# A change to a kernel

A Trainium2 kernel in Tile for eight cores. Each change is traced through the code before it is run; then its result is given, and at the end why.

## The inputs

From the reference program:

~~~python
D_MODEL = 1024
BATCH = 1
SEQ = 512
DEPTH = 2
NORM_EPS = 1e-6
NEG_INF = -1e30
Q_BLOCK = 128
PLE_DIM = 256
D_FF = 2816
MLA_NOPE = 64
MLA_ROPE = 32
MLA_V = 64
MLA_HEADS = D_MODEL // MLA_V
MLA_Q_LORA = 384
MLA_KV_LORA = 256
ROPE_THETA = 10000.0
SWA_HEAD_DIM = 64
SWA_HEADS = D_MODEL // SWA_HEAD_DIM
SWA_KV_HEADS = 4
WINDOW = 128
DIFF_HEAD_DIM = 64
DIFF_HEADS = D_MODEL // (2 * DIFF_HEAD_DIM)
REL_BUCKETS = 32
REL_MAX_DIST = 128
IN_WIDTHS = (MLA_Q_LORA, MLA_KV_LORA, MLA_ROPE,
             SWA_HEADS * SWA_HEAD_DIM, SWA_KV_HEADS * SWA_HEAD_DIM, SWA_KV_HEADS * SWA_HEAD_DIM,
             DIFF_HEADS * 2 * DIFF_HEAD_DIM, DIFF_HEADS * 2 * DIFF_HEAD_DIM, DIFF_HEADS * 2 * DIFF_HEAD_DIM,
             D_MODEL, D_MODEL, D_MODEL)
IN_WIDTH = sum(IN_WIDTHS)
IN_SPLITS = tuple(int(v) for v in np.cumsum(IN_WIDTHS)[:-1])
kernel_name = 'hybrid_gated_mla_swa_diff_encoder'
~~~

The reference program's inputs, by name, type and shape, before any split over the cores:

~~~text
x: bfloat16 [1, 512, 1024]
p: bfloat16 [2, 1, 512, 256]
ffn1_norm: bfloat16 [2, 1024]
ffn1_w_gate: bfloat16 [2, 1024, 2816]
ffn1_w_up: bfloat16 [2, 1024, 2816]
ffn1_w_down: bfloat16 [2, 2816, 1024]
mix_norm: bfloat16 [2, 1024]
w_in: bfloat16 [2, 1024, 8352]
mla_q_norm: bfloat16 [2, 384]
mla_w_uq: bfloat16 [2, 384, 1536]
mla_kv_norm: bfloat16 [2, 256]
mla_w_ukv: bfloat16 [2, 256, 2048]
swa_sink: bfloat16 [2, 16]
diff_lambda_q1: bfloat16 [2, 64]
diff_lambda_k1: bfloat16 [2, 64]
diff_lambda_q2: bfloat16 [2, 64]
diff_lambda_k2: bfloat16 [2, 64]
diff_subln: bfloat16 [2, 128]
rel_table: bfloat16 [32, 24]
w_out: bfloat16 [2, 1024, 1024]
ffn2_norm: bfloat16 [2, 1024]
ffn2_w_gate: bfloat16 [2, 1024, 2816]
ffn2_w_up: bfloat16 [2, 1024, 2816]
ffn2_w_down: bfloat16 [2, 2816, 1024]
ple_norm: bfloat16 [2, 1024]
ple_w_gate: bfloat16 [2, 1024, 1024]
ple_w_proj: bfloat16 [2, 256, 1024]
final_norm: bfloat16 [1024]
~~~

## The kernel

This version passes the check below. Parts that the changes do not touch are left out, as marked.

~~~python
import math
import numpy as np
import ml_dtypes
import concourse.bass as bass
from concourse import mybir
A = mybir.AluOpType
AF = mybir.ActivationFunctionType
BF = mybir.dt.bfloat16
F32 = mybir.dt.float32
HF = mybir.dt.float16
I32 = mybir.dt.int32
AX = mybir.AxisListType.X
RG = [list(range(8))]
EPS = 1e-6
FW = (128, 128, 96)
# ... lines 16 to 27 left out
def _consts():
    c = {}
    ident = np.eye(128, dtype=np.float32)
# ... lines 31 to 47 left out
    ss = np.concatenate([-sin, sin], 0)
    c["csk"] = np.stack([np.tile(cc, (4, 1)), np.tile(ss, (4, 1))], 1).astype(np.float32).copy()
# ... lines 50 to 55 left out
def kernel(tc, ins, outs):
    nc = tc.nc
    out = outs[0]
    V, S, T, G = nc.vector, nc.scalar, nc.tensor, nc.gpsimd
    dma = nc.sync.dma_start
    pid = nc.partition_id()
    C = _consts()
    dr = {k: nc.inline_tensor(v, name=f"c_{k}") for k, v in C.items()}
    with (
        tc.tile_pool(name="const", bufs=1) as cp,
        tc.tile_pool(name="wff", bufs=2) as wfp,
        tc.tile_pool(name="wmix", bufs=1) as wmp,
        tc.tile_pool(name="st", bufs=1) as stp,
        tc.tile_pool(name="ex", bufs=2) as exp_,
# ... lines 70 to 104 stand in the diff
            p = big()
            T.matmul(p[:, 0:82], grow[0:82, :], ident[0:82, 0:82], start=True, stop=True)
            V.tensor_copy(out=gains[:].rearrange("p a b -> p (a b)"), in_=p[:, 0:72])
            g5p = p[:, 72:82].rearrange("p (l k) -> p l k", l=2)
            V.tensor_scalar(g5[:, :, 0:3], g5p[:, :, 0:3], math.sqrt(384.0), None, A.mult)
            V.tensor_scalar(g5[:, :, 3:5], g5p[:, :, 3:5], 16.0, None, A.mult)
# ... lines 111 to 118 stand in the diff
        def ldk(out, in_, step):
# ... lines 120 to 139 stand in the diff
        flip = cp.tile([128, 128], BF, name="flip")
        csq = cp.tile([128, 2, 512], F32, name="csq")
        pt = cp.tile([64, 2, 256], BF, name="pt")
        sinkb = cp.tile([128, 2, 2], BF, name="sinkb")
# ... lines 144 to 165 stand in the diff
            w["wc"] = wc = wmp.tile([128, 8, 672], BF, name="wc")
            ldk(wc[:], src[:, :, 0:672], 2)
            w["wh"] = wh = wmp.tile([128, 8, 4, 128], BF, name="wh")
            w["wv"] = wv = wmp.tile([128, 8, 192], BF, name="wv")
            w["wg"] = wg = wmp.tile([128, 8, 3, 128], BF, name="wgt")
# ... lines 171 to 205 stand in the diff
            return wo
        def load_ple(l):
            w = {}
            w["pg"] = pg = wmp.tile([128, 8, 1024], BF, name="pg", tag="w16")
            ldk(pg[:], ins["ple_w_gate"][l].rearrange("(k p) f -> p k f", p=128), 1)
            w["pp"] = pp = wmp.tile([128, 2, 1024], BF, name="pp")
            ldk(pp[:], ins["ple_w_proj"][l].rearrange("(k p) f -> p k f", p=128), 1)
# ... lines 213 to 223 stand in the diff
            t = pool.tile(shape, F32, name=f"t{nm}")
            V.tensor_scalar(yi[:].bitcast(I32), x[:].bitcast(I32), 1, -1, A.logical_shift_right, A.bitwise_xor)
            V.tensor_scalar_add_int(y[:].bitcast(I32), yi[:].bitcast(I32), 0x5F3759DF + 1)
            for _ in range(2):
                V.tensor_tensor(t[:], y[:], y[:], A.mult)
                V.scalar_tensor_tensor(t[:], t[:], -0.5, x[:], A.mult, A.mult)
                V.scalar_tensor_tensor(y[:], t[:], 1.5, y[:], A.add, A.mult)
            return y
        def bc(ap2, n):
            return ap2.unsqueeze(2).to_broadcast([ap2.shape[0], ap2.shape[1], n])
        def norm(ch, gi, dt=HF):
            sq = wk.tile([128, 8, 32], BF, name="sq")
            S.activation(sq[:], h[ch][:], AF.Square)
            ms = small()
# ... lines 238 to 244 stand in the diff
            u = wk.tile([128, 8, 32], dt, name="u")
            V.tensor_tensor(u[:], hg[:], r[:].unsqueeze(1).to_broadcast([128, 8, 32]), A.mult)
            return u
        def xchg(dst, src, ch, **kw):
            reducing = "reduce" in kw
            with tc.collective(replica_groups=RG, shared_outs=[dst], shared_ins=[src] if reducing else [],
                               sems=1, stream=ch) as cc:
                (s,) = cc.sems
                n = cc.remote_dma_broadcast_einops(dst, src, remote_sem=s, **kw)
                cc.wait_inc(s, n, acquire=[dst], acquire_for_writing=[src] if reducing else [])
        def gather_u(u, ch):
# ... lines 256 to 262 stand in the diff
                p = big()
                for k in range(8):
# ... lines 265 to 275 stand in the diff
                for i in range(2):
                    for j, fw in enumerate(FW):
                        n = 2 * n2 + i
                        T.matmul(p[:, 256 * i:256 * i + 256], wd[0:fw, j, 128 * n:128 * n + 128], hm[0:fw, j, :],
                                 start=(j == 0), stop=(j == 2))
# ... lines 281 to 318 stand in the diff
            V.memset(e5[:, 1, :], 256 * EPS)
# ... lines 320 to 326 stand in the diff
            V.tensor_reduce(sm[:], pr[:], AX, A.add)
            S.activation(sm[:], sm[:], AF.Exp)
            V.tensor_tensor(nlam[:], sm[:, 2:4], sm[:, 0:2], A.subtract)
            for l in range(2):
                li = 0.8 - 0.6 * math.exp(-0.3 * l)
                V.tensor_scalar(nlam[:, l:l + 1], nlam[:, l:l + 1], -li, None, A.add)
                V.tensor_scalar(sub[:, l], slb[:, l], 0.5 * (1.0 - li), None, A.mult)
            gs["sub"], gs["nlam"] = sub, nlam
            sink = cp.tile([128, 2, 2], F32, name="sink")
            V.tensor_copy(out=sink[:], in_=sinkb[:])
            nsink = cp.tile([128, 2, 2], F32, name="nsink")
# ... lines 338 to 350 stand in the diff
            pc3 = pc[:].rearrange("p (s t) -> p s t", t=32)
            for s in range(7):
                lt = wc[:, :, 128 * s:128 * s + 128] if s < 5 else wkr[:, :, s - 5, :]
                for k in range(8):
                    T.matmul(pc3[:, s, :], lt[:, k, :], u[:, k, :], start=(k == 0), stop=(k == 7))
# ... lines 356 to 375 left out
            Cg = exp_.tile([128, 8, 6, 32], HF, name="Cg")
            xchg(Cg[:], co[:], 2 + ch, repeat="R p k f -> S p R k f")
            return Cg
        def mix_alloc():
            m = {}
            m["qb"] = m1.tile([128, 512], HF, name="qb")
            m["kb"] = m1.tile([128, 512], HF, name="kb")
            m["qc"] = m1.tile([128, 512], HF, name="qc")
            m["kc"] = m1.tile([128, 512], HF, name="kc")
            m["vv"] = m1.tile([128, 4, 192], HF, name="vv")
            m["tg"] = m1.tile([128, 4, 3, 128], HF, name="tg")
            m["qa"] = m1.tile([128, 2, 512], HF, name="qa")
            m["ka"] = m1.tile([128, 2, 512], HF, name="ka")
            m["va"] = m1.tile([128, 4, 128], HF, name="va")
            return m
# ... lines 391 to 397 stand in the diff
                for i, s in enumerate(pair):
                    for k in range(8):
                        T.matmul(p[:, 256 * i:256 * i + 256], wh[:, k, s, :], U2[:, k, :], start=(k == 0), stop=(k == 7))
                for i, s in enumerate(pair):
                    src = p[:, 256 * i:256 * i + 256]
                    if i == 0:
                        S.activation(m["qb" if s == 0 else "qc"][:, sl], src, AF.Copy, scale=0.125)
                    else:
                        V.tensor_copy(out=m["kb" if s == 1 else "kc"][:, sl], in_=src)
            p = big()
            for tt in range(2):
                for k in range(8):
                    T.matmul(p[:, 192 * tt:192 * tt + 192], U2[:, k, 128 * tt:128 * tt + 128], wv[:, k, :],
                             start=(k == 0), stop=(k == 7))
            S.activation(m["vv"][:, 2 * ch:2 * ch + 2, 0:64], p[:, 0:384].rearrange("p (a b) -> p a b", a=2)[:, :, 0:64],
# ... lines 413 to 418 stand in the diff
                for k in range(8):
                    T.matmul(p[:, 0:384], U2[:, k, 128 * tt:128 * tt + 128], w["wg"][:, k].rearrange("p a b -> p (a b)"),
                             start=(k == 0), stop=(k == 7))
                S.activation(m["tg"][:, tok].rearrange("p a b -> p (a b)"), p[:, 0:384], AF.Tanh, scale=0.5)
                V.tensor_scalar(m["tg"][:, tok, 0:2, :], m["tg"][:, tok, 0:2, :], 1.0, None, A.add)
                V.scalar_tensor_tensor(m["tg"][:, tok, 2, :], m["tg"][:, tok, 2, :], 1.0, gs["sub"][:, l], A.add, A.mult)
        def mix_mla(l, ch, Cg, w, m):
            sl = slice(256 * ch, 256 * ch + 256)
            p = big()
            for hh in range(2):
                for i in range(3):
                    T.matmul(p[:, 256 * hh:256 * hh + 256], w["uq"][:, i, 128 * hh:128 * hh + 128], Cg[:, :, i, :],
                             start=(i == 0), stop=(i == 2))
            V.tensor_tensor(m["qa"][:, :, sl], p[:].rearrange("p (a b) -> p a b", a=2), csq[:, :, sl], A.mult)
            p = big()
            for i in range(2):
                T.matmul(p[:, 0:256], w["uk"][:, i].rearrange("p a b -> p (a b)"), Cg[:, :, 3 + i, :],
                         start=(i == 0), stop=(i == 1))
            S.activation(m["ka"][0:64, 0, sl], p[0:64, 0:256], AF.Copy)
            S.activation(m["ka"][64:128, 1, sl], p[64:128, 0:256], AF.Copy)
            v8 = lambda ap: ap.rearrange("p (r t) -> p r t", r=8)
            V.tensor_copy(out=v8(m["ka"][64:128, 0, sl]), in_=Cg[64:128, :, 5, :])
            V.tensor_copy(out=v8(m["ka"][0:64, 1, sl]), in_=Cg[0:64, :, 5, :])
            cT = wk2.tile([128, 2, 256], HF, name="cT")
            V.tensor_copy(out=cT[:].rearrange("p k (r t) -> p r k t", r=8), in_=Cg[:, :, 3:5, :])
            for tt in range(2):
                for i in range(2):
                    T.matmul(p[:, 256 + 128 * tt:384 + 128 * tt], cT[:, i, 128 * tt:128 * tt + 128],
                             w["uv"][:, i].rearrange("p a b -> p (a b)"), start=(i == 0), stop=(i == 1))
            S.activation(m["va"][:, 2 * ch:2 * ch + 2, :], p[:, 256:512].rearrange("p (a b) -> p a b", a=2), AF.Copy, scale=0.5)
        def attn(l, ch, m, gs):
# ... lines 450 to 457 stand in the diff
                for q in range(2):
                    for hh in range(2):
                        yield ("b", q, hh)
                    for c in range(2):
# ... lines 462 to 465 left out
            def s0(u):
                kind, q, i = u
                qt = 2 * ch + q
# ... lines 469 to 475 stand in the diff
                elif kind == "c":
                    T.matmul(p[:], m["qc"][hs, qs], m["kc"][hs, :], start=True, stop=True)
                else:
                    T.matmul(p[:], m["qa"][:, i, qs], m["ka"][:, i, :], start=True, stop=True)
                d["n"] = 128 * (d["k1"] - d["k0"])
                d["c0"] = 128 * d["k0"] - 128 * qt + 384
            def s1(u):
                kind, q, i = u
                d = st[u]
                n, p = d["n"], d["S"]
                nm = wk.tile(f1, F32, name="nm")
                P = d["P"] = wk.tile([128, 512], HF, name="P")
                s = d["s"] = wk.tile(f1, F32, name="s")
                if kind == "a":
# ... lines 490 to 496 stand in the diff
                if kind == "b":
                    es = d["es"] = wk.tile(f1, F32, name="es")
                    S.activation(es[:], gs["sink"][:, l, i:i + 1], AF.Exp, bias=nm[:])
                S.activation(P[:, 0:n], L[:, 0:n], AF.Exp, bias=nm[:], scale=-1.0, accum_out=s[:])
            def s2(u):
# ... lines 502 to 505 left out
                if kind == "b":
                    V.tensor_tensor(d["s"][:], d["s"][:], d["es"][:], A.add)
                V.reciprocal(r[:], d["s"][:])
                if kind == "c":
                    D = d["D"] = wk.tile([128, 128], HF, name="D")
                    if i == 0:
# ... lines 512 to 523 stand in the diff
                        T.transpose(pt_[:, 128 * b:128 * b + 128], d["P"][:, 128 * b:128 * b + 128], identh[:])
                PT = d["PT"] = wk.tile([128, 4, 128], HF, name="PT")
                o = PT[:, 0:nb, :].rearrange("p a b -> p (a b)")
                if kind == "a" and i == 0:
                    V.tensor_copy(out=o, in_=pt_[:, 0:d["n"]])
                else:
                    S.activation(o, pt_[:, 0:d["n"]], AF.Copy)
            def s3(u):
# ... lines 532 to 534 left out
                if kind == "c":
# ... lines 536 to 539 left out
                    ss = wk.tile(f1, F32, name="ss")
                    junk = wk.tile([128, 128], BF, name="junk")
# ... lines 542 to 550 left out
                for b in range(nb):
                    v = m["va"][:, b, hs] if kind == "a" else m["vv"][:, d["k0"] + b, 0:64]
                    T.matmul(o, d["PT"][:, b, :], v, start=(b == 0), stop=(b == nb - 1))
# ... lines 554 to 560 stand in the diff
                V.tensor_tensor(a[:, 1, :], a[:, 1, :], a[:, 2, :], A.add)
                mt = wk.tile([128, 128], HF, name="mt")
                V.tensor_tensor(mt[:], a[:, 0, :], a[:, 1, :], A.add)
                p = pst.tile([128, 128], HF, name="pmg", tag="pt")
                T.transpose(p[:], mt[:], identh[:])
                S.activation(mg[:, 4 * q:4 * q + 4, :].rearrange("p a b -> p (a b)"), p[:], AF.Copy)
            us = list(units())
# ... lines 568 to 571 left out
            M = exp_.tile([128, 8, 32], HF, name="M")
            xchg(M[:], mg[:], ch, rearrange="R p S f -> S p R f")
            return M
        def wout(ch, M, wo):
            p = big()
            for n in range(8):
                for r in range(8):
                    T.matmul(p[:, 32 * n:32 * n + 32], wo[:, r, 128 * n:128 * n + 128], M[:, r, :], start=(r == 0), stop=(r == 7))
            V.tensor_tensor(h[ch][:], h[ch][:], p[:, 0:256].rearrange("p (a b) -> p a b", a=8), A.add)
        def ple(l, ch, u, w):
            p = big()
            for n in range(8):
                for k in range(8):
                    T.matmul(p[:, 32 * n:32 * n + 32], w["pg"][:, k, 128 * n:128 * n + 128], u[:, k, :], start=(k == 0), stop=(k == 7))
            for n in range(8):
# ... lines 587 to 651 stand in the diff
~~~

## The check

Each version is built for the chip and then run in the instruction-level simulator with its race detector on. The run must end, and the outputs must be finite and agree with the reference within bounds. A version can fail by a data race, a semaphore race, a deadlock, NaN or inf, wrong values, a read of memory that it has not written, or a refusal by the build. The simulator fills memory that was never written with NaN and refuses most reads of bytes that still belong to an earlier tile. Tile gives a tile its slot at its first write; tiles of one tag take their slots in the order in which the code first writes them, while other ready work may be reordered; a deadlock over slots is found when the kernel is built.

## Change 1, to the kernel above

~~~diff
--- before.py
+++ after.py
@@ -70,35 +70,33 @@
         tc.tile_pool(name="wk", bufs=3) as wk,
         tc.tile_pool(name="wk2", bufs=2) as wk2,
         tc.tile_pool(name="m1", bufs=1) as m1,
-        tc.tile_pool(name="psb", bufs=3, space=bass.MemoryType.PSUM) as psb,
+        tc.tile_pool(name="psS", bufs=3, space=bass.MemoryType.PSUM) as psS,
+        tc.tile_pool(name="psb", bufs=2, space=bass.MemoryType.PSUM) as psb,
+        tc.tile_pool(name="psa", bufs=1, space=bass.MemoryType.PSUM) as psa,
         tc.tile_pool(name="pst", bufs=2, space=bass.MemoryType.PSUM) as pst,
-        tc.tile_pool(name="psa", bufs=1, space=bass.MemoryType.PSUM) as psa,
+        tc.tile_pool(name="psc", bufs=1, space=bass.MemoryType.PSUM) as psc,
         tc.tile_pool(name="pss", bufs=2, space=bass.MemoryType.PSUM) as pss,
     ):
         def big():
             return psb.tile([128, 512], F32, name="big", tag="big")
         def small():
-            return pss.tile([128, 512], F32, name="small", tag="small")
-        xt = cp.tile([64, 1024], BF, name="xt", tag="xt")
-        for ch in range(2):
-            dma(out=xt[32 * ch:32 * ch + 32, :], in_=ins["x"][0, bass.ds(pid * 32 + 256 * ch, 32), :])
+            return pss.tile([128, 128], F32, name="small", tag="small")
+        xa = wmp.tile([128, 8, 1024], BF, name="xa", tag="w16")
+        xsrc = ins["x"][0].rearrange("(j p) d -> p j d", p=128)
+        for j in range(2):
+            dma(out=xa[:, j, :], in_=xsrc[:, j, :])
         ident = cp.tile([128, 128], BF, name="ident")
-        dma(out=ident[:], in_=dr["ident"][:, :])
+        nc.scalar.dma_start(out=ident[:], in_=dr["ident"][:, :])
+        GN = ["ffn1_norm", "mix_norm", "ffn2_norm", "ple_norm"]
+        grow = cp.tile([84, 128], BF, name="grow")
+        for i, g in enumerate(GN):
+            (nc.scalar if i == 0 else G).dma_start(out=grow[16 * i:16 * i + 16, :], in_=ins[g].rearrange("l (k p) -> (l k) p", p=128))
+        G.dma_start(out=grow[64:72, :], in_=ins["final_norm"].rearrange("(k p) -> k p", p=128))
+        for l in range(2):
+            nc.scalar.dma_start(out=grow[72 + 5 * l:75 + 5 * l, :], in_=ins["mla_q_norm"][l].rearrange("(k p) -> k p", p=128))
+            nc.scalar.dma_start(out=grow[75 + 5 * l:77 + 5 * l, :], in_=ins["mla_kv_norm"][l].rearrange("(k p) -> k p", p=128))
         identh = cp.tile([128, 128], HF, name="identh")
         V.tensor_copy(out=identh[:], in_=ident[:])
-        GN = ["ffn1_norm", "mix_norm", "ffn2_norm", "ple_norm"]
-        grow = cp.tile([84, 128], BF, name="grow")
-        qd = [nc.scalar.dma_start, nc.gpsimd.dma_start]
-        nd = [0]
-        def tiny(out, in_):
-            nd[0] += 1
-            return qd[nd[0] % 2](out=out, in_=in_)
-        for i, g in enumerate(GN):
-            tiny(grow[16 * i:16 * i + 16, :], ins[g].rearrange("l (k p) -> (l k) p", p=128))
-        tiny(grow[64:72, :], ins["final_norm"].rearrange("(k p) -> k p", p=128))
-        for l in range(2):
-            tiny(grow[72 + 5 * l:75 + 5 * l, :], ins["mla_q_norm"][l].rearrange("(k p) -> k p", p=128))
-            tiny(grow[75 + 5 * l:77 + 5 * l, :], ins["mla_kv_norm"][l].rearrange("(k p) -> k p", p=128))
         gains = cp.tile([128, 9, 8], F32, name="gains")
         g5 = cp.tile([128, 2, 5], F32, name="g5")
         def setup_gains():
@@ -111,8 +109,8 @@
         bulk = []
         def ld(out, in_):
             d = dma(out=out, in_=in_)
-            if len(bulk) >= 3:
-                tc.add_manual_dep(d.ins, bulk[-3].ins.name,
+            if len(bulk) >= depth[0]:
+                tc.add_manual_dep(d.ins, bulk[-depth[0]].ins.name,
                                   mybir.DependencyInfo(mybir.DependencyClass.Sync, mybir.DependencyReason.DATA),
                                   reason="bounded bulk loads in flight")
             bulk.append(d)
@@ -120,20 +118,32 @@
             n = out.shape[1]
             for a in range(0, n, step):
                 ld(out[:, a:a + step], in_[:, a:a + step])
+        depth = [8]
         ones_m = cp.tile([128, 128], BF, name="ones_m")
         V.memset(ones_m[:], 1.0 / 1024)
         ones = cp.tile([128, 128], BF, name="ones")
         V.memset(ones[:], 1.0)
-        def load_ffn(l, w):
+        def load_ffn(l, w, mid=None):
             wg = wfp.tile([128, 8, 352], BF, name="wg")
             wu = wfp.tile([128, 8, 352], BF, name="wu")
             wd = wfp.tile([128, 3, 1024], BF, name="wd")
             ldk(wg[:], ins[f"{w}_w_gate"][l].rearrange("(k p) f -> p k f", p=128), 4)
             ldk(wu[:], ins[f"{w}_w_up"][l].rearrange("(k p) f -> p k f", p=128), 4)
+            if mid is not None:
+                mid()
             ldk(wd[:, 0:2, :], ins[f"{w}_w_down"][l, 0:256, :].rearrange("(k p) f -> p k f", p=128), 1)
             ld(wd[0:96, 2, :], ins[f"{w}_w_down"][l, 256:352, :])
             return wg, wu, wd
-        ffw = {(0, 1): load_ffn(0, "ffn1")}
+        xt = cp.tile([64, 1024], BF, name="xt", tag="xt")
+        def load_x2():
+            for j in range(2, 4):
+                ld(xa[:, j, :], xsrc[:, j, :])
+        def load_own():
+            for ch in range(2):
+                ld(xt[32 * ch:32 * ch + 32, :], ins["x"][0, bass.ds(pid * 32 + 256 * ch, 32), :])
+        ffw = {(0, 1): load_ffn(0, "ffn1", load_x2)}
+        load_own()
+        depth[0] = 3
         csk = cp.tile([128, 2, 2, 32], F32, name="csk")
         tab = cp.tile([33, 4], BF, name="tab")
         onehot = cp.tile([33, 1024], BF, name="onehot")
@@ -144,22 +154,23 @@
         lqk = cp.tile([128, 4, 2, 64], BF, name="lqk")
         slb = cp.tile([128, 2, 128], BF, name="slb")
         def load_consts():
-            for ch in range(2):
-                nc.scalar.dma_start(out=csk[:, :, ch, :], in_=dr["csk"][:, :, bass.ds(pid * 32 + 256 * ch, 32)])
             V.memset(tab[32:33, :], 1.0)
             with nc.allow_non_contiguous_dma(reason="tiny table"):
                 nc.scalar.dma_start(out=tab[0:32, 0:2], in_=ins["rel_table"][:, bass.ds(pid * 2, 2)])
                 nc.scalar.dma_start(out=tab[0:32, 2:3], in_=ins["rel_table"][:, bass.ds(pid + 16, 1)])
             nc.scalar.dma_start(out=onehot[:], in_=dr["onehot"][:, :])
             nc.scalar.dma_start(out=flip[:], in_=dr["flip"][:, :])
-            for l in range(2):
-                for ch in range(2):
-                    G.dma_start(out=pt[32 * ch:32 * ch + 32, l, :], in_=ins["p"][l, 0, bass.ds(pid * 32 + 256 * ch, 32), :])
             with nc.allow_non_contiguous_dma(reason="broadcast"):
                 for i, nm in enumerate(("q1", "k1", "q2", "k2")):
                     G.dma_start(out=lqk[:, i], in_=ins[f"diff_lambda_{nm}"][:, :].partition_broadcast(128))
                 G.dma_start(out=sinkb[:], in_=ins["swa_sink"][:, bass.ds(pid * 2, 2)].partition_broadcast(128))
                 G.dma_start(out=slb[:], in_=ins["diff_subln"][:, :].partition_broadcast(128))
+        def load_consts2():
+            for ch in range(2):
+                ld(csk[:, :, ch, :], dr["csk"][:, :, bass.ds(pid * 32 + 256 * ch, 32)])
+            for l in range(2):
+                for ch in range(2):
+                    ld(pt[32 * ch:32 * ch + 32, l, :], ins["p"][l, 0, bass.ds(pid * 32 + 256 * ch, 32), :])
         def load_mix(l):
             w = {}
             src = ins["w_in"][l].rearrange("(k p) f -> p k f", p=128)
@@ -171,35 +182,41 @@
             ldk(wh[:, :, 0, :], src[:, :, bass.ds(pid * 128 + 672, 128)], 4)
             ld(wh[:, :, 1, 0:64], src[:, :, bass.ds((pid // 2) * 64 + 1696, 64)])
             ld(wv[:, :, 0:64], src[:, :, bass.ds((pid // 2) * 64 + 1952, 64)])
-            G.tensor_copy(out=wh[:, :, 1, 64:128], in_=wh[:, :, 1, 0:64])
             ldk(wh[:, :, 2, :], src[:, :, bass.ds(pid * 128 + 2208, 128)], 4)
             ldk(wh[:, :, 3, :], src[:, :, bass.ds(pid * 128 + 3232, 128)], 4)
             ldk(wv[:, :, 64:192], src[:, :, bass.ds(pid * 128 + 4256, 128)], 4)
             for j in range(3):
                 ldk(wg[:, :, j, :], src[:, :, bass.ds(pid * 128 + 5280 + 1024 * j, 128)], 4)
-            w["wkr"] = wkr = wmp.tile([128, 8, 2, 128], BF, name="wkr")
-            for r in range(4):
-                G.tensor_copy(out=wkr[:, :, 0, 32 * r:32 * r + 32], in_=wc[:, :, 640:672])
-                G.tensor_copy(out=wkr[:, :, 1, 32 * r:32 * r + 16], in_=wc[:, :, 656:672])
-                G.tensor_copy(out=wkr[:, :, 1, 32 * r + 16:32 * r + 32], in_=wc[:, :, 640:656])
-            uqr = wmp.tile([128, 3, 192], BF, name="uqr")
-            ukr = wmp.tile([128, 2, 256], BF, name="ukr")
+            w["uqr"] = uqr = wmp.tile([128, 3, 192], BF, name="uqr")
+            w["ukr"] = ukr = wmp.tile([128, 2, 256], BF, name="ukr")
             ld(uqr[:], ins["mla_w_uq"][l].rearrange("(k p) f -> p k f", p=128))
             ld(ukr[:], ins["mla_w_ukv"][l].rearrange("(k p) f -> p k f", p=128))
+            return w
+        def arrange_c(w):
+            wc = w["wc"]
+            w["wkr"] = wkr = wmp.tile([128, 8, 2, 128], BF, name="wkr")
+            V.tensor_copy(out=wkr[:, :, 0, :].rearrange("p k (r c) -> p k r c", r=4),
+                          in_=wc[:, :, 640:672].unsqueeze(2).to_broadcast([128, 8, 4, 32]))
+            sw = wkr[:, :, 1, :].rearrange("p k (r c) -> p k r c", r=4)
+            V.tensor_copy(out=sw[:, :, :, 0:16], in_=wc[:, :, 656:672].unsqueeze(2).to_broadcast([128, 8, 4, 16]))
+            V.tensor_copy(out=sw[:, :, :, 16:32], in_=wc[:, :, 640:656].unsqueeze(2).to_broadcast([128, 8, 4, 16]))
+        def arrange_h(w):
+            wh, uqr, ukr = w["wh"], w["uqr"], w["ukr"]
+            V.tensor_copy(out=wh[:, :, 1, 64:128], in_=wh[:, :, 1, 0:64])
             w["uq"] = uq = wmp.tile([128, 3, 256], BF, name="uq")
-            G.tensor_copy(out=uq[:, :, 0:96], in_=uqr[:, :, 0:96])
-            G.tensor_copy(out=uq[:, :, 96:112], in_=uqr[:, :, 80:96])
-            G.tensor_copy(out=uq[:, :, 112:128], in_=uqr[:, :, 64:80])
-            G.tensor_copy(out=uq[:, :, 128:160], in_=uqr[:, :, 160:192])
-            G.tensor_copy(out=uq[:, :, 160:176], in_=uqr[:, :, 176:192])
-            G.tensor_copy(out=uq[:, :, 176:192], in_=uqr[:, :, 160:176])
-            G.tensor_copy(out=uq[:, :, 192:256], in_=uqr[:, :, 96:160])
+            cpy = lambda o, i: S.activation(o, i, AF.Copy)
+            cpy(uq[:, :, 0:96], uqr[:, :, 0:96])
+            cpy(uq[:, :, 96:112], uqr[:, :, 80:96])
+            cpy(uq[:, :, 112:128], uqr[:, :, 64:80])
+            cpy(uq[:, :, 128:160], uqr[:, :, 160:192])
+            cpy(uq[:, :, 160:176], uqr[:, :, 176:192])
+            cpy(uq[:, :, 176:192], uqr[:, :, 160:176])
+            cpy(uq[:, :, 192:256], uqr[:, :, 96:160])
             w["uk"] = uk = wmp.tile([128, 2, 2, 64], BF, name="uk")
             w["uv"] = uv = wmp.tile([128, 2, 2, 64], BF, name="uv")
             ukr4 = ukr[:].rearrange("p k (h c) -> p k h c", h=2)
-            G.tensor_copy(out=uk[:], in_=ukr4[:, :, :, 0:64])
-            G.tensor_copy(out=uv[:], in_=ukr4[:, :, :, 64:128])
-            return w
+            V.tensor_copy(out=uk[:], in_=ukr4[:, :, :, 0:64])
+            V.tensor_copy(out=uv[:], in_=ukr4[:, :, :, 64:128])
         def load_wo(l):
             wo = wmp.tile([128, 8, 1024], BF, name="wo", tag="w16")
             ldk(wo[:], ins["w_out"][l].rearrange("(k p) f -> p k f", p=128), 1)
@@ -213,11 +230,12 @@
             return w
         h = [stp.tile([128, 8, 32], F32, name=f"h{ch}") for ch in range(2)]
         pT = stp.tile([128, 2, 2, 64], BF, name="pT")
-        ps = big()
-        for k in range(8):
-            T.matmul(ps[:, 64 * k:64 * k + 64], xt[:, 128 * k:128 * k + 128], ident[0:64, 0:64], start=True, stop=True)
-        for ch in range(2):
-            V.tensor_copy(out=h[ch][:], in_=ps[:].rearrange("p (k t) -> p k t", k=8)[:, :, 32 * ch:32 * ch + 32])
+        def own_h():
+            ps = big()
+            for k in range(8):
+                T.matmul(ps[:, 64 * k:64 * k + 64], xt[:, 128 * k:128 * k + 128], ident[0:64, 0:64], start=True, stop=True)
+            for ch in range(2):
+                V.tensor_copy(out=h[ch][:], in_=ps[:].rearrange("p (k t) -> p k t", k=8)[:, :, 32 * ch:32 * ch + 32])
         def newton(x, shape, pool, nm):
             yi = pool.tile(shape, F32, name=f"yi{nm}")
             y = pool.tile(shape, F32, name=f"y{nm}")
@@ -238,7 +256,7 @@
             for k in range(8):
                 T.matmul(ms[:, 0:32], ones_m[:], sq[:, k, :], start=(k == 0), stop=(k == 7))
             hg = wk2.tile([128, 8, 32], F32, name="hg")
-            G.tensor_tensor(hg[:], h[ch][:], bc(gains[:, gi, :], 32), A.mult)
+            V.tensor_tensor(hg[:], h[ch][:], bc(gains[:, gi, :], 32), A.mult)
             x = wk.tile([128, 32], F32, name="nx")
             V.tensor_scalar(x[:], ms[:, 0:32], EPS, None, A.add)
             r = newton(x, [128, 32], wk, "n")
@@ -256,7 +274,41 @@
             U = exp_.tile([128, 8, 8, 32], HF, name="U")
             xchg(U[:], u[:], ch, repeat="R p k f -> S p R k f")
             return U
-        def ffn(ch, U, w):
+        def first_u():
+            us = xa[:, 4:8, :].bitcast(HF).rearrange("p (c j) d -> p c j d", c=2)
+            Us = []
+            for ch in range(2):
+                ss = wk.tile([128, 2], F32, name="fss")
+                x = wk.tile([128, 2], F32, name="fx")
+                for j in range(2):
+                    junk = wk2.tile([128, 512], F32, name="L", tag="L")
+                    S.activation(junk[:].bitcast(BF), xa[:, 2 * ch + j, :], AF.Square, accum_out=ss[:, j:j + 1])
+                V.tensor_scalar(x[:], ss[:], 1.0 / 1024, EPS, A.mult, A.add)
+                r = newton(x, [128, 2], wk, "f")
+                for j in range(2):
+                    V.tensor_scalar(us[:, ch, j, :], xa[:, 2 * ch + j, :], r[:, j:j + 1], None, A.mult)
+                U = exp_.tile([128, 8, 8, 32], HF, name="U")
+                for k2 in range(4):
+                    p = psS.tile([128, 2, 256], HF, name="tU", tag="S")
+                    for i in range(2):
+                        for j in range(2):
+                            T.transpose(p[:, i, 128 * j:128 * j + 128], us[:, ch, j, 256 * k2 + 128 * i:256 * k2 + 128 * i + 128], identh[:])
+                    for i in range(2):
+                        k = 2 * k2 + i
+                        o = U[:, :, k, :]
+                        i_ = p[:, i, :].rearrange("p (r t) -> p r t", r=8)
+                        e = S.activation(o, i_, AF.Copy, scale=gains[:, 0, k:k + 1]) if i == 0 else \
+                            V.tensor_scalar(o, i_, gains[:, 0, k:k + 1], None, A.mult)
+                        indep(U, e)
+                Us.append(U)
+            return Us
+        prev = {}
+        def indep(t, e):
+            lst = prev.setdefault(id(t), (t, []))[1]
+            for d in lst:
+                tc.declare_no_dep(e.ins, d.ins, reason="disjoint strided slices")
+            lst.append(e)
+        def ffn_gu(ch, U, w):
             wg, wu, wd = w
             hm = wk2.tile([128, 3, 256], HF, name="hm")
             for j, fw in enumerate(FW):
@@ -265,11 +317,14 @@
                     T.matmul(p[0:fw, 0:256], wg[:, k, 128 * j:128 * j + fw], U[:, :, k, :], start=(k == 0), stop=(k == 7))
                 for k in range(8):
                     T.matmul(p[0:fw, 256:512], wu[:, k, 128 * j:128 * j + fw], U[:, :, k, :], start=(k == 0), stop=(k == 7))
-                t = wk.tile([128, 256], F32, name="th")
+                t = wk2.tile([128, 256], F32, name="th")
                 S.activation(t[0:fw], p[0:fw, 0:256], AF.Tanh, scale=0.5)
-                a = wk.tile([128, 256], F32, name="ag")
+                a = wk2.tile([128, 256], F32, name="ag")
                 V.scalar_tensor_tensor(a[0:fw], t[0:fw], 1.0, p[0:fw, 0:256], A.add, A.mult)
                 V.scalar_tensor_tensor(hm[0:fw, j, :], a[0:fw], 0.25 / 16, p[0:fw, 256:512], A.mult, A.mult)
+            return hm
+        def ffn_dn(ch, hm, w):
+            wd = w[2]
             part = exp_.tile([128, 8, 8, 32], HF, name="part")
             for n2 in range(4):
                 p = big()
@@ -281,38 +336,41 @@
                 for i in range(2):
                     o = part[:, :, 2 * n2 + i, :]
                     i_ = p[:, 256 * i:256 * i + 256].rearrange("p (s t) -> p s t", s=8)
-                    if i == 0:
-                        S.activation(o, i_, AF.Copy)
-                    else:
-                        V.tensor_copy(out=o, in_=i_)
-            red = exp_.tile([128, 8, 32], HF, name="red")
-            xchg(red[:], part[:], ch, reduce="R p S k f -> S p k f", op=A.add)
-            V.scalar_tensor_tensor(h[ch][:], red[:], 16.0, h[ch][:], A.mult, A.add)
+                    indep(part, S.activation(o, i_, AF.Copy) if i == 0 else V.tensor_copy(out=o, in_=i_))
+            rv = exp_.tile([128, 8, 256], HF, name="rv")
+            xchg(rv[:], part[:].rearrange("p s k t -> p s (k t)"), ch, rearrange="R p S f -> S p R f")
+            return rv
+        def fin(ch, rv):
+            p = big()
+            for r in range(8):
+                T.matmul(p[:, 0:256], identh[:], rv[:, r, :], start=(r == 0), stop=(r == 7))
+            V.scalar_tensor_tensor(h[ch][:].rearrange("p a b -> p (a b)"), p[:, 0:256], 16.0,
+                                   h[ch][:].rearrange("p a b -> p (a b)"), A.mult, A.add)
         def setup_tables():
             gs = dict()
             bt = [stp.tile([128, 896], BF, name=f"bt{i}") for i in range(3)]
-            gv = cp.tile([3, 1024], BF, name="gv")
+            gv = wk2.tile([128, 1024], BF, name="gv", tag="L")
             gd = nc.dram_tensor("gd", [3, 1024], BF)
             for half in range(2):
                 p = big()
                 sl = slice(512 * half, 512 * half + 512)
                 T.matmul(p[0:2, :], tab[0:33, 0:2], onehot[0:33, sl], start=True, stop=True)
                 S.activation(gv[0:2, sl], p[0:2, :], AF.Copy)
-            gv2 = cp.tile([1, 1024], BF, name="gv2", tag="xt")
+            gv2 = wk2.tile([128, 1024], BF, name="gv2", tag="L")
             for half in range(2):
                 p = big()
                 sl = slice(512 * half, 512 * half + 512)
                 T.matmul(p[0:1, :], tab[0:32, 2:3], onehot[0:32, sl], start=True, stop=True)
                 S.activation(gv2[0:1, sl], p[0:1, :], AF.Copy)
-            dma(out=gd[0:2, :], in_=gv[0:2, :])
-            dma(out=gd[2:3, :], in_=gv2[0:1, :])
+            G.dma_start(out=gd[0:2, :], in_=gv[0:2, :])
+            G.dma_start(out=gd[2:3, :], in_=gv2[0:1, :])
+            bd = wfp.tile([128, 3, 1024], BF, name="bd", tag="wd")
+            G.dma_start(out=bd[:, :, 0:896], in_=bass.AP(gd, 0, [[1, 128], [1024, 3], [1, 896]]))
             for i in range(3):
-                d = cp.tile([128, 896], BF, name="bd")
-                dma(out=d[:], in_=bass.AP(gd, 1024 * i, [[1, 128], [1, 896]]))
                 for half in range(2):
-                    p = big()
-                    T.matmul(p[:, 0:448], flip[:], d[:, 448 * half:448 * half + 448], start=True, stop=True)
-                    S.activation(bt[i][:, 448 * half:448 * half + 448], p[:, 0:448], AF.Copy)
+                    p = psS.tile([128, 512], F32, name="S", tag="S")
+                    T.matmul(p[:, 0:448], flip[:], bd[:, i, 448 * half:448 * half + 448], start=True, stop=True)
+                    V.tensor_copy(out=bt[i][:, 448 * half:448 * half + 448], in_=p[:, 0:448])
             gs["bt"] = bt
             e5 = cp.tile([128, 2, 32], F32, name="e5")
             V.memset(e5[:, 0, :], 384 * EPS)
@@ -320,7 +378,7 @@
             gs["e5"] = e5
             sub = cp.tile([128, 2, 128], F32, name="sub")
             nlam = cp.tile([128, 2], F32, name="nlam")
-            pr = cp.tile([128, 4, 64], F32, name="pr", tag="bd")
+            pr = wk2.tile([128, 4, 64], F32, name="pr", tag="th")
             sm = cp.tile([128, 4], F32, name="sm")
             V.tensor_tensor(pr[:, 0:2], lqk[:, 0], lqk[:, 1], A.mult)
             V.tensor_tensor(pr[:, 2:4], lqk[:, 2], lqk[:, 3], A.mult)
@@ -338,13 +396,14 @@
             V.tensor_scalar(nsink[:], sinkb[:], -1.0, None, A.mult)
             gs["nsink"] = nsink
             gs["sink"] = sink
+            return gs
+        def setup_pt():
             p = big()
             for l in range(2):
                 for k in range(2):
                     o = (2 * l + k) * 64
                     T.matmul(p[:, o:o + 64], pt[:, l, 128 * k:128 * k + 128], ident[0:64, 0:64], start=True, stop=True)
             S.activation(pT[:].rearrange("p l k t -> p (l k t)"), p[:, 0:256], AF.Copy)
-            return gs
         def mix_c(l, ch, u, w, gs):
             wc, wkr = w["wc"], w["wkr"]
             pc = big()
@@ -391,7 +450,7 @@
         def mix_in(l, ch, U, w, m, gs):
             wh, wv = w["wh"], w["wv"]
             sl = slice(256 * ch, 256 * ch + 256)
-            U2 = m1.tile([128, 8, 256], HF, name="U2")
+            U2 = wk2.tile([128, 8, 256], HF, name="U2")
             V.tensor_copy(out=U2[:].rearrange("p k (r t) -> p r k t", r=8), in_=U[:])
             for pair in ((0, 1), (2, 3)):
                 p = big()
@@ -413,6 +472,8 @@
                          AF.Copy, scale=0.5)
             S.activation(m["vv"][:, 2 * ch:2 * ch + 2, 64:192],
                          p[:, 0:384].rearrange("p (a b) -> p a b", a=2)[:, :, 64:192], AF.Copy)
+            return U2
+        def gates(l, ch, U2, w, m, gs):
             for tt in range(2):
                 p = big()
                 tok = 2 * ch + tt
@@ -450,8 +511,7 @@
             bt = gs["bt"]
             f1 = [128, 1]
             oab = psa.tile([128, 2, 2, 128], F32, name="oab")
-            ocp = small()
-            oc = ocp[:, 0:256].rearrange("p (a b) -> p a b", a=2)
+            oc = psc.tile([128, 2, 128], F32, name="oc")
             rs = {}
             accs = [wk2.tile([128, 3, 128], F32, name="accs") for _ in range(2)]
             def units():
@@ -469,7 +529,7 @@
                 hs = slice(64 * i, 64 * i + 64)
                 qs = slice(128 * qt, 128 * qt + 128)
                 d = st[u] = {"k0": 0, "k1": 4}
-                p = d["S"] = big()
+                p = d["S"] = psS.tile([128, 512], F32, name="S", tag="S")
                 if kind == "b":
                     d["k0"], d["k1"] = max(qt - 1, 0), min(qt + 2, 4)
                     T.matmul(p[:, 0:128 * (d["k1"] - d["k0"])], m["qb"][hs, qs], m["kb"][hs, 128 * d["k0"]:128 * d["k1"]], start=True, stop=True)
@@ -490,7 +550,7 @@
                     V.tensor_reduce(nm[:], p[:], AX, A.max, negate=True)
                     S.activation(P[:], p[:], AF.Exp, bias=nm[:], accum_out=s[:])
                     return
-                L = wk.tile([128, 512], F32, name="L")
+                L = wk2.tile([128, 512], F32, name="L", tag="L")
                 b = bt[i if kind == "b" else 2][:, d["c0"]:d["c0"] + n]
                 init = gs["nsink"][:, l, i:i + 1] if kind == "b" else 3e38
                 V.tensor_tensor_reduce(L[:, 0:n], p[:, 0:n], b, -1.0, init, A.add, A.min, nm[:])
@@ -512,12 +572,21 @@
                         V.tensor_scalar(D[:], ident[:], r[:], None, A.mult)
                         return
                     V.tensor_scalar(D[:], ident[:], r[:], gs["nlam"][:, l:l + 1], A.mult, A.mult)
-                    pt_ = pst.tile([128, 512], F32, name="ptf", tag="pt")
                     d0 = st[("c", q, 0)]
-                    for b in range(4):
-                        for x in (d0, d):
-                            T.matmul(pt_[:, 128 * b:128 * b + 128], x["P"][:, 128 * b:128 * b + 128], x["D"][:],
-                                     start=(x is d0), stop=(x is d))
+                    PT = d["PT"] = wk.tile([128, 4, 128], HF, name="PT")
+                    for b2 in range(2):
+                        pt_ = pst.tile([128, 256], F32, name="ptf", tag="pt")
+                        for bi in range(2):
+                            b = 2 * b2 + bi
+                            for x in (d0, d):
+                                T.matmul(pt_[:, 128 * bi:128 * bi + 128], x["P"][:, 128 * b:128 * b + 128], x["D"][:],
+                                         start=(x is d0), stop=(x is d))
+                        o = PT[:, 2 * b2:2 * b2 + 2, :].rearrange("p a b -> p (a b)")
+                        if b2 == 0:
+                            V.tensor_copy(out=o, in_=pt_[:])
+                        else:
+                            S.activation(o, pt_[:], AF.Copy)
+                    return
                 else:
                     pt_ = pst.tile([128, 512], HF, name="pth", tag="pt")
                     for b in range(nb):
@@ -554,7 +623,6 @@
                 V.scalar_tensor_tensor(accs[q][:, x, hs], o, rs[u][:], m["tg"][:, 2 * ch + q, x, hs], A.mult, A.mult)
                 if u[0] == "a" and i == 1:
                     finish(q)
-            mgp = psa.tile([128, 256], HF, name="mgp", tag="mgp") if False else None
             mg = wk2.tile([128, 8, 32], HF, name="mg")
             def finish(q):
                 a = accs[q]
@@ -587,65 +655,87 @@
                 for k in range(2):
                     T.matmul(p[:, 256 + 32 * n:288 + 32 * n], w["pp"][:, k, 128 * n:128 * n + 128], pT[:, l, k, 32 * ch:32 * ch + 32],
                              start=(k == 0), stop=(k == 1))
-            t = wk.tile([128, 256], F32, name="th")
+            t = wk2.tile([128, 256], F32, name="th")
             S.activation(t[:], p[:, 0:256], AF.Tanh, scale=0.5)
-            a = wk.tile([128, 256], F32, name="ag")
+            a = wk2.tile([128, 256], F32, name="ag")
             V.scalar_tensor_tensor(a[:], t[:], 1.0, p[:, 256:512], A.add, A.mult)
             hf = h[ch][:].rearrange("p a b -> p (a b)")
             V.scalar_tensor_tensor(hf, a[:], 0.5, hf, A.mult, A.add)
+        load_consts()
         setup_gains()
-        U = [gather_u(norm(ch, 0), ch) for ch in range(2)]
-        load_consts()
-        gs = None
+        U = first_u()
         mw = load_mix(0)
-        dma(out=csq[:], in_=dr["csq"][:, :, :])
+        load_consts2()
+        ld(csq[:], dr["csq"][:, :, :])
+        depth[0] = 2
         wo = load_wo(0)
         ffw[(0, 2)] = load_ffn(0, "ffn2")
         ffw[(1, 1)] = load_ffn(1, "ffn1")
+        gs = setup_tables()
+        own_h()
         for l in range(2):
-            Um, Cg = [None] * 2, [None] * 2
-            for ch in range(2):
-                ffn(ch, U[ch], ffw[(l, 1)])
-                if gs is None:
-                    gs = setup_tables()
+            Um, Cg, U2 = [None] * 2, [None] * 2, [None] * 2
+            m = mix_alloc()
+            f1 = ffw[(l, 1)]
+            rv = [None] * 2
+            rv[0] = ffn_dn(0, ffn_gu(0, U[0], f1), f1)
+            hm = ffn_gu(1, U[1], f1)
+            def tail(ch):
+                fin(ch, rv[ch])
                 u = norm(ch, 2 + l)
                 Um[ch] = gather_u(u, ch)
                 Cg[ch] = mix_c(l, ch, u, mw, gs)
-            m = mix_alloc()
-            for ch in range(2):
-                mix_in(l, ch, Um[ch], mw, m, gs)
-            for ch in range(2):
-                mix_mla(l, ch, Cg[ch], mw, m)
+            arrange_c(mw)
+            tail(0)
+            rv[1] = ffn_dn(1, hm, f1)
+            arrange_h(mw)
+            U2[0] = mix_in(l, 0, Um[0], mw, m, gs)
+            mix_mla(l, 0, Cg[0], mw, m)
+            tail(1)
+            if l == 0:
+                setup_pt()
+            gates(l, 0, U2[0], mw, m, gs)
+            U2[1] = mix_in(l, 1, Um[1], mw, m, gs)
+            mix_mla(l, 1, Cg[1], mw, m)
             U = [None] * 2
+            M = attn(l, 0, m, gs)
+            gates(l, 1, U2[1], mw, m, gs)
             if l == 0:
                 mw = load_mix(1)
-            for ch in range(2):
-                M = attn(l, ch, m, gs)
-                wout(ch, M, wo)
-                U[ch] = gather_u(norm(ch, 4 + l), ch)
+            wout(0, M, wo)
+            U[0] = gather_u(norm(0, 4 + l), 0)
+            M = attn(l, 1, m, gs)
+            f2 = ffw[(l, 2)]
+            rv[0] = ffn_dn(0, ffn_gu(0, U[0], f2), f2)
+            wout(1, M, wo)
+            U[1] = gather_u(norm(1, 4 + l), 1)
             pw = load_ple(l)
             if l == 0:
                 wo = load_wo(1)
                 ffw[(1, 2)] = load_ffn(1, "ffn2")
             U2 = [None] * 2
-            for ch in range(2):
-                ffn(ch, U[ch], ffw[(l, 2)])
+            hm = ffn_gu(1, U[1], f2)
+            def tail2(ch):
+                fin(ch, rv[ch])
                 ple(l, ch, norm(ch, 6 + l), pw)
                 if l == 0:
                     U2[ch] = gather_u(norm(ch, 1), ch)
-                else:
-                    y = norm(ch, 8, BF)
-                    ob = wk2.tile([128, 256], BF, name="ob")
-                    p = big()
-                    for k in range(8):
-                        j = k // 2
-                        T.matmul(p[32 * j:32 * j + 32, 128 * (k % 2):128 * (k % 2) + 128], y[:, k, :], ident[:], start=True, stop=True,
-                                 tile_position=(0, 32 * j))
-                    S.activation(ob[:], p[:, 0:256], AF.Copy)
-                    og = exp_.tile([128, 8, 256], BF, name="og", tag="U")
-                    xchg(og[:], ob[:], ch, repeat="R p f -> S p R f")
-                    for j in range(4):
-                        e = nc.sync if j % 2 == 0 else nc.scalar
-                        e.dma_start(out=out[0, 256 * ch:256 * ch + 256, 256 * j:256 * j + 256].rearrange("(r p) f -> p r f", p=32),
-                                    in_=og[32 * j:32 * j + 32])
+                    return
+                y = norm(ch, 8, BF)
+                ob = wk2.tile([128, 256], BF, name="ob")
+                p = big()
+                for k in range(8):
+                    j = k // 2
+                    T.matmul(p[32 * j:32 * j + 32, 128 * (k % 2):128 * (k % 2) + 128], y[:, k, :], ident[:], start=True, stop=True,
+                             tile_position=(0, 32 * j))
+                S.activation(ob[:], p[:, 0:256], AF.Copy)
+                og = exp_.tile([128, 8, 256], BF, name="og", tag="U")
+                xchg(og[:], ob[:], ch, repeat="R p f -> S p R f")
+                for j in range(4):
+                    e = nc.sync if j % 2 == 0 else nc.scalar
+                    e.dma_start(out=out[0, 256 * ch:256 * ch + 256, 256 * j:256 * j + 256].rearrange("(r p) f -> p r f", p=32),
+                                in_=og[32 * j:32 * j + 32])
+            tail2(0)
+            rv[1] = ffn_dn(1, hm, f2)
+            tail2(1)
             U = U2
~~~

### Trace

1. The hunks in order.
 - Pools: `psb` goes from 3 to 2 bufs; `psS` (3) and `psc` (1) are new; `small()` shrinks to [128,128].
 - Head: `xa` (tag `w16`) holds the first tokens of x; the `grow` loads change queues.
 - `ld` takes its depth from a list; `load_ffn` gains `mid`; `xt` is loaded later.
 - `load_consts` is split in two; the arranging copies leave `load_mix` for `arrange_c` and `arrange_h`, on V and S.
 - `own_h` becomes a function; `norm` moves one multiply from G to V.
 - `first_u` and `indep` are new; `ffn` splits into `ffn_gu`, `ffn_dn`, `fin`, and the reduce becomes an exchange into `rv`.
 - `setup_tables`: `gv`, `gv2` take tag `L`; `bd` becomes one `wfp` tile with tag `wd`; `pr` takes tag `th`; `setup_pt` is separate.
 - Attention: `oc` in `psc`, scores in `psS`, `ptf` in two halves.
 - The main order is rewritten.

2. PSUM space. Bytes per partition: `psS` 3·2048 = 6144; `psb` 2·2048 = 4096; `psa` 2048; `pst` 2·1024 (`pth` is 512·2, `ptf` 256·4); `psc` 1024; `pss` 2·512 = 1024. The sum is 16384, exactly the 16 KiB that the Trainium skill's PSUM page gives. Counted as one bank per buffer it would be 11 against 8. The sizes are cut to fill 8 banks by bytes, so this is a risk if the allocator pads each small buffer to a bank; the printed lines do not show which happens.

3. `first_u`, the indices. `xa[:, j]` holds token 128j+p. For `ch`, j = 0, 1 give tokens 256ch+128j+p, and `us` takes planes 4 to 7, which no DMA writes. At k2=0, i=0 the transpose reads columns 0:128; at k2=3, i=1 columns 896:1024, so k=7. `i_` splits 256 tokens as (r t) with r=8, t=32, which is the gathered layout of `U`. `junk` is 512 F32 viewed as 1024 BF, matching the input row. Gain column `gains[:, 0, k]` is written by `setup_gains`, called before. The values and shapes agree.

4. `indep`. Does `tc.declare_no_dep(e.ins, d.ins, ...)` also drop the order between the S read and the V read of one PSUM bank? In `ffn_dn`, S reads `p[:, 0:256]` and V reads `p[:, 256:512]` of one tile, hence one bank, and the pair is declared independent. The Trainium skill's PSUM page counts read against read in one bank and quadrant as a collision. Whether the declaration covers only `part` or the whole instruction pair is not printed; possible, not certain.

5. The exchange into `rv`. `part` viewed as p S (k t) is [128,8,256], and `rearrange="R p S f -> S p R f"` is the form already used for `mg`. `fin` adds eight identity matmuls into `p[:, 0:256]` with start at r=0 and stop at r=7, then multiplies by 16. The sum replaces the reduce, and the layout (k t) equals that of `h`. Closed by the shapes.

6. Tag `w16`, pool `wmp`, bufs=1. First writes in order: `xa`, `wo` of layer 0, `pg` of layer 0, `wo` of layer 1, `pg` of layer 1. `xa` is last read by `first_u`, whose inputs are `xa`, `gains` and `identh`; none needs `wo`. `pg` waits for both `wout` calls, which come before it. No cycle here.

7. Tag `L` in `wk2`, bufs=2: `junk` four times, then `gv`, `gv2`, then `L` of attention. `gv` ends with the DMA to `gd`, `gv2` likewise; neither needs a later `L`. Closed.

8. Tag `wd` in `wfp`, bufs=2, which now also holds `bd`. First writes in code order, up to `bd`:
 - W0: `ffw = {(0, 1): load_ffn(0, "ffn1", load_x2)}`;
 - W1: `ffw[(0, 2)] = load_ffn(0, "ffn2")`;
 - W2: `ffw[(1, 1)] = load_ffn(1, "ffn1")`;
 - W3: `bd = wfp.tile([128, 3, 1024], BF, name="bd", tag="wd")`, inside `gs = setup_tables()`, called after both loads.
 W0 and W1 take the two slots. W2 waits for a release. W0 is last read in `rv[1] = ffn_dn(1, hm, f1)` of layer 0, so W2 takes that slot after it. W3 then needs W1 or W2 released.

9. Can W1 be released without `bd`? W1 is read by `ffn_dn(0, ffn_gu(0, U[0], f2), f2)` and `ffn_dn(1, hm, f2)` in layer 0. `U[0]` there is `gather_u(norm(0, 4 + l), 0)` after `wout(0, M, wo)`, which changes `h[0]` by `M`. `M` comes from `attn(l, 0, m, gs)`, whose step `s1` reads `b = bt[i if kind == "b" else 2][:, ...]`. `bt` is written by `V.tensor_copy(out=bt[i]...)` from the matmul on `bd[:, i, ...]`. So W1's release needs `bd` written, and `bd` needs a slot.

10. Can W2 be released without `bd`? W2 is read in layer 1 by `ffn_dn` with `ffw[(1, 1)]`, on `U = U2` gathered after layer 0's second feed-forward and `ple`. That lies behind the same attention. Both holders of the slots wait on `bt`.

11. Could `bd` be written before W2, into W0's slot? Tiles of one tag are first written in the order in which the code writes them, and the `ld` of W2 stands before `setup_tables()`. `bd`'s DMA on G may be ready early, but its slot comes after W2's. In the version before, `bd` was a `cp` tile with its own tag, so no weight held it; that separation is gone. The cycle is bd → release of W1 → layer 0 attention → bt → bd, on every schedule.

12. Remaining places. `arrange_c` runs before `tail(0)`, which reads `wkr`, and `arrange_h` before `mix_in` and `mix_mla`, which read `wh`, `uq`, `uk`, `uv`; all bytes have a writer. `own_h` precedes `fin`. `setup_pt` precedes `ple`. The `gd` pattern ends at 127+2048+895 = 3070 of 3072 elements.

13. Weighing. The bank packing of step 2 and the dropped order of step 4 are possible faults that rest on builder behaviour. The slot cycle on `wd` is certain from the printed call order with two buffers, and it is found while the kernel is built. The forecast is a deadlock over slots.

Verdict before the run: it deadlocks (chance of passing: 5 in 100).

### Result

The version was refused by the build.

~~~text
ValueError: Not enough space for pool "psc" with 2 kb per partition, max_allocated=0 in MemoryType.PSUM. There was 0 banks left
Pool allocated at kernel.py:77
~~~

## Trying a fix

Step 2 left open whether buffers are padded to banks; the message settles it. `psS` 3, `psb` 2, `psa` 1 and `pst` 2 take all 8 banks, each buffer one of 2 kb, so "psc" finds 0 left and `pss` would want 2 more: 11 in all. The added `psS` and `psc` pools set it off. A repair must save three banks: `psS` at 2, `pst` at 1, and `oc` back in a second-sized `small` slot of `pss`. Keeping `pss` at 2 leaves a slot for the norms while `oc` is held, and scores keep their own pool. Steps 8 to 11 show a further fault, the `wd` slot cycle through `bd`. Calling `setup_tables()` before the second and third weight loads lets `bd` take the free slot and leave it early.

~~~diff
--- before.py
+++ after.py
@@ -71,9 +71,8 @@
         tc.tile_pool(name="wk2", bufs=2) as wk2,
         tc.tile_pool(name="m1", bufs=1) as m1,
-        tc.tile_pool(name="psS", bufs=3, space=bass.MemoryType.PSUM) as psS,
+        tc.tile_pool(name="psS", bufs=2, space=bass.MemoryType.PSUM) as psS,
         tc.tile_pool(name="psb", bufs=2, space=bass.MemoryType.PSUM) as psb,
         tc.tile_pool(name="psa", bufs=1, space=bass.MemoryType.PSUM) as psa,
-        tc.tile_pool(name="pst", bufs=2, space=bass.MemoryType.PSUM) as pst,
-        tc.tile_pool(name="psc", bufs=1, space=bass.MemoryType.PSUM) as psc,
+        tc.tile_pool(name="pst", bufs=1, space=bass.MemoryType.PSUM) as pst,
         tc.tile_pool(name="pss", bufs=2, space=bass.MemoryType.PSUM) as pss,
     ):
@@ -512,5 +511,5 @@
             f1 = [128, 1]
             oab = psa.tile([128, 2, 2, 128], F32, name="oab")
-            oc = psc.tile([128, 2, 128], F32, name="oc")
+            oc = pss.tile([128, 2, 128], F32, name="oc", tag="small")
             rs = {}
             accs = [wk2.tile([128, 3, 128], F32, name="accs") for _ in range(2)]
@@ -670,7 +669,7 @@
         depth[0] = 2
         wo = load_wo(0)
+        gs = setup_tables()
         ffw[(0, 2)] = load_ffn(0, "ffn2")
         ffw[(1, 1)] = load_ffn(1, "ffn1")
-        gs = setup_tables()
         own_h()
         for l in range(2):
~~~

The banks now count 2 + 2 + 1 + 1 + 2 = 8. Every `pt` tile is released by its own copy, and every score tile by its own `s1`, so fewer buffers close no slot cycle. The `wd` order becomes first weights, `bd`, then the rest, and `bd` needs no later weight. What may remain hidden is the SBUF total, a live pair of tiles in the left-out lines, or a race from `declare_no_dep`. The known faults are closed, so passing is somewhat likelier than not. Chance of passing: 66 in 100.

The patched version failed with a data race.

~~~text
concourse.bass_interp.WorkerRaceCondition: Worker process crashed during simulation: 1 (exit code 1), 3 (exit code 1), 4 (exit code 1), 5 (exit code 1), 6 (exit code 1), 8 (exit code 1)
Worker 1 raised bass_rust.PsumBankConflict: PSUM bank conflict (core 0): Activation READ(tU_227) and the earlier DVE READ(tU_227) both use PSUM bank 0, partitions 0-31, and nothing orders them: the earlier instruction is DVE instruction #31 and engine Activation is only synchronized with DVE instructions through #27. Two engines may not access one 2048-byte PSUM bank within the same 32-partition quadrant at the same time, reads included and whether or not their bytes overlap (here partitions 0-127 on DVE and 0-127 on Activation): the bank is one single-ported RAM per partition and the hardware [cut]
[cut]
~~~

### A second try, on top of the first

The build now passes, so the bank shortage and any slot deadlock are gone; a fault that they hid shows. It is step 4's open question, met first in `first_u`. One `tU` tile fills part of one bank. For `i == 0` ScalarE reads `p[:, 0, :]`, for `i == 1` VectorE reads `p[:, 1, :]`, both over partitions 0-127. `indep(U, e)` declares the two instructions independent because their outputs in `U` are disjoint, and that also drops the order over the bank. DVE instruction #31 therefore reads bank 0 while Activation is synchronized only through #27. `indep(part, ...)` in `ffn_dn` has the same slip. The message is cut after "the hardware". Both readers of one PSUM tile need one engine; choosing it by `k2` and by `n2` keeps the declaration true.

~~~diff
--- before.py
+++ after.py
@@ -297,5 +297,5 @@
                         o = U[:, :, k, :]
                         i_ = p[:, i, :].rearrange("p (r t) -> p r t", r=8)
-                        e = S.activation(o, i_, AF.Copy, scale=gains[:, 0, k:k + 1]) if i == 0 else \
+                        e = S.activation(o, i_, AF.Copy, scale=gains[:, 0, k:k + 1]) if k2 % 2 == 0 else \
                             V.tensor_scalar(o, i_, gains[:, 0, k:k + 1], None, A.mult)
                         indep(U, e)
@@ -336,5 +336,5 @@
                     o = part[:, :, 2 * n2 + i, :]
                     i_ = p[:, 256 * i:256 * i + 256].rearrange("p (s t) -> p s t", s=8)
-                    indep(part, S.activation(o, i_, AF.Copy) if i == 0 else V.tensor_copy(out=o, in_=i_))
+                    indep(part, S.activation(o, i_, AF.Copy) if n2 % 2 == 0 else V.tensor_copy(out=o, in_=i_))
             rv = exp_.tile([128, 8, 256], HF, name="rv")
             xchg(rv[:], part[:].rearrange("p s k t -> p s (k t)"), ch, rearrange="R p S f -> S p R f")
~~~

Two reads of one tile now follow each other in one engine's queue. Reads on different engines belong to different tiles: either in different banks, or in one slot whose next matmul or transpose waits for the earlier readers. Values, shapes and bank counts stay the same. The remaining risk is a fault later in the run that the crash hid, such as another conflict, a race over an exchange buffer, or wrong values. That leaves passing likely but not sure. Chance of passing: 76 in 100.

The patched version passed the check.

The run confirms both patches together for the check; the patched version was not run on a chip. They cure the faults and give up the S and V overlap inside one PSUM tile, the third `psS` buffer, the second `pst` buffer and the `psc` pool. "Both readers of one PSUM tile need one engine" is too strong: two engines with an order between them would do. No run tested the moved `setup_tables()` alone.

## Why change 1 failed

The allocator pads every PSUM buffer to a bank, and the Trainium skill's PSUM page supplies the 8 banks of 2 KiB. Before the change `oc` came from `small()`, and the pools filled exactly 8.

The hidden fault has its own rule: two engines may not access one bank and quadrant at once, reads included. The old `ffn` declared nothing, so Tile kept that order. Disjoint outputs alone do not make two instructions independent.

On a chip. The build refuses this version, so no program exists and nothing reaches a chip.

The trace in hindsight. Step 2 went wrong. Its byte sum of 16384 is right, and it even wrote "11 against 8". It then left the matter at "the printed lines do not show which happens". A PSUM tile is padded to a bank by a stated rule of the allocator, so 11 banks settled a certain refusal. Step 13 ranked it merely possible and forecast a deadlock instead.

The cycle on `wd` in steps 8 to 11 follows from the printed order, but no run shows it: the first patch moved `setup_tables()` ahead of W1 and W2 together with the bank repair. Step 11 calls the old `bd` tag its own, but `pr` shared it.

Step 4 asked the right question and left it open. The run answers it: the declaration drops the order over the bank as well. The run met it in `first_u`, which the step did not name. In the patched version each PSUM tile of those two loops is drained by one engine.

To carry over. When a change adds PSUM pools or shrinks their tiles, and no tile is above 2 KiB per partition, count banks as buffers, each rounded up to 2 KiB, and not bytes. More than 8 is a build refusal. Before declaring two instructions independent, compare the bytes of all their operands and, where they run on two engines, the PSUM banks and quadrants of all their operands too, inputs and outputs alike.
